# A change to a kernel

A Trainium2 kernel in raw Bass. Each change is traced through the code before it is run; then its result is given, and at the end why.

## The inputs

From the reference program:

~~~python
D_MODEL = 1024
BATCH = 1
SEQ = 512
DEPTH = 1
DEC_BATCH = 1
DEC_SEQ = 32
PAST_LEN = 512
CHUNK = 64
GLA_HEADS = 4
GLA_DV = D_MODEL // 2 // GLA_HEADS
GLA_DK = GLA_DV // 2
GLA_GATE_RANK = 16
GLA_TAU = 16.0
GLA_WIDTH = GLA_HEADS * GLA_DV
SWA_HEAD_DIM = 64
SWA_Q_HEADS = D_MODEL // 2 // SWA_HEAD_DIM
SWA_KV_HEADS = 2
SWA_GROUP = SWA_Q_HEADS // SWA_KV_HEADS
SWA_WIDTH = SWA_Q_HEADS * SWA_HEAD_DIM
WINDOW = 128
WINDOW_CHUNKS = WINDOW // CHUNK
MIX_WIDTH = GLA_WIDTH + SWA_WIDTH
N_GROUPS = 4
EXPERTS_PER_GROUP = 8
EXPERT_FF = 256
TOP_K_INNER = 2
DEEPNORM_ALPHA = (2.0 * DEPTH) ** 0.25
DEEPNORM_BETA = (8.0 * DEPTH) ** -0.25
LN_EPS = 1e-5
NEG_INF = -1e30
IN_SPLITS = (GLA_HEADS * GLA_DK, GLA_HEADS * GLA_DK, GLA_WIDTH, GLA_WIDTH, GLA_GATE_RANK,
             SWA_WIDTH, SWA_KV_HEADS * SWA_HEAD_DIM, SWA_KV_HEADS * SWA_HEAD_DIM)
IN_WIDTH = sum(IN_SPLITS)
kernel_name = "hymba_gla_swa_sink_hmoe_deepnorm_adaln_stream_step"
~~~

The reference program's inputs, by name, type and shape:

~~~text
x_prompt: float32 [1, 512, 1024]
x_sample: float32 [1, 32, 1024]
c_prompt: float32 [1, 1024]
c_sample: float32 [1, 1024]
state_gla: float32 [1, 1, 4, 64, 128]
cache_swa_k: float32 [1, 1, 128, 2, 64]
cache_swa_v: float32 [1, 1, 128, 2, 64]
ada_w: float32 [1, 1024, 6144]
ada_b: float32 [1, 6144]
w_in: float32 [1, 1024, 2320]
gla_a2_w: float32 [1, 16, 256]
gla_a2_b: float32 [1, 256]
gla_norm_w: float32 [1, 128]
swa_sinks: float32 [1, 8]
w_o: float32 [1, 1024, 1024]
ln1_g: float32 [1, 1024]
ln1_b: float32 [1, 1024]
router_g_w: float32 [1, 1024, 4]
router_g_b: float32 [1, 4]
router_e_w: float32 [1, 4, 1024, 8]
router_e_b: float32 [1, 4, 8]
moe_w_gate: float32 [1, 4, 8, 1024, 256]
moe_w_up: float32 [1, 4, 8, 1024, 256]
moe_w_down: float32 [1, 4, 8, 256, 1024]
ln2_g: float32 [1, 1024]
ln2_b: float32 [1, 1024]
~~~

## The kernel

This version passes the check below. Parts that the changes do not touch are left out, as marked.

~~~python
import concourse.bass as bass
from concourse import mybir
from contextlib import ExitStack
def hymba_stream_step(nc, x_prompt, x_sample, c_prompt, c_sample, state_gla, cache_swa_k, cache_swa_v,
                      ada_w, ada_b, w_in, gla_a2_w, gla_a2_b, gla_norm_w, swa_sinks, w_o, ln1_g, ln1_b,
                      router_g_w, router_g_b, router_e_w, router_e_b, moe_w_gate, moe_w_up, moe_w_down,
                      ln2_g, ln2_b,
                      y_prompt, y_sample, state_prompt, k_prompt, v_prompt, state_sample, k_sample, v_sample):
    f32, i32, bf16 = mybir.dt.float32, mybir.dt.int32, mybir.dt.bfloat16
    f32r = mybir.dt.float32r
    ALU = mybir.AluOpType
    ACT = mybir.ActivationFunctionType
    AX = mybir.AxisListType
    P = 128
    D = x_prompt.shape[2]
    KD = D // P
    LP, LS = x_prompt.shape[1], x_sample.shape[1]
    T = LP + LS
    NP = LP // P
    NT = NP + 1
    ROWS = [P] * NP + [LS]
    CH = 64
    NCH = LP // CH
    H, DK, DV = state_gla.shape[2:]
    HD = cache_swa_k.shape[4]
    NQ = swa_sinks.shape[1]
    WIN = cache_swa_k.shape[2]
    KW = WIN + P
    NG, NE = router_g_w.shape[2], router_e_w.shape[3]
    E = NG * NE
    FF = moe_w_gate.shape[4]
    NF = FF // P
    ALPHA = 2.0 ** 0.25
    EPS = 1e-5
    O_GQ, O_GK, O_GV, O_GR, O_GA = 0, H * DK, 2 * H * DK, 2 * H * DK + H * DV, 2 * H * DK + 2 * H * DV
    RANK = gla_a2_w.shape[1]
    O_SQ = O_GA + RANK
    O_SK = O_SQ + NQ * HD
    O_SV = O_SK + 2 * HD
    UC = 256
    C = 64
    PAIRS = 2 * T
    NOV = PAIRS // (C + 1)
    OVT = (T - 1) // C
    NBLK = E + NOV
    EMPTY = 4096
    R = 5
    HALF = D // 2
    mod_d = nc.dram_tensor("mod_scratch", [2, 6 * D], f32).ap()
    h2_d = nc.dram_tensor("h2_scratch", [2 * T, HALF], f32).ap()
    acc_d = nc.dram_tensor("sum_rows", [2 * T, HALF], f32).ap()
    def cols(w, c, n):
        return w[:, c:c + n].rearrange("(k p) n -> p k n", p=P)
    NR = 6
# ... lines 55 to 57 left out
    NA = 6 * D // UC
    LEAD = [0, 2, 1, 3]
    for p in LEAD:
        units += [("ada", 2 * p), ("ada", 2 * p + 1)]
    WIN_UNITS = ["gq", "gk", "sq0", "sq1", "kv", "gv0", "gv1", "gr0", "gr1"]
# ... lines 63 to 74 left out
    with ctx:
        def sb(name, shape, dt=f32):
            return ctx.enter_context(nc.sbuf_tensor(name, shape, dt))
        def sem(name):
            return ctx.enter_context(nc.semaphore(name))
        bank = [ctx.enter_context(nc.psum_tensor(f"bank{i}", [P, 512], f32)) for i in range(8)]
        def place_r(name, shape):
            with nc.sbuf_tensor(name, shape, f32r) as t:
                return t
# ... lines 84 to 94 left out
        S = sb("S", [P, NCH + 3, 2, DV])
# ... lines 96 to 104 left out
        shsc = sb("shsc", [P, 4 * KD])
        wga = sb("wga", [P, KD, RANK])
        a2w = sb("a2w", [RANK, H * DK])
        a2b = sb("a2b", [P, H * DK])
# ... lines 109 to 118 left out
        before = sb("before", [P, P])
# ... lines 120 to 145 left out
        def early_sb(name, shape):
            return early.enter_context(nc.sbuf_tensor(name, shape, f32))
        hL = place_r("h_low", [P, KD, T])
        areaA = early_sb("areaA", [P, KD, T])
        hT, mixT = areaA, areaA
        areaB = early_sb("areaB", [P, 8 * T * 2])
        GW = 2 * T
        def area_b(i, n=1):
            return areaB[:, i * GW:(i + n) * GW]
# ... lines 155 to 159 left out
        gv = areaC[:, 0:NT * H * DV].rearrange("p (j n) -> p j n", j=NT)
        wga_r = areaC_r[:, 9 * D:9 * D + 2 * KD * RANK].rearrange("p (i k n) -> p i k n", i=2, k=KD)
        wH = [ring_r[:, NR - 1, :], S_r[:, 2 * DV:2 * DV + KD * UC]]
        gt2st = areaC[0:98, 7 * D:7 * D + UC]
        grg = areaC[:, NT * 512:2 * NT * 512].rearrange("p (j n) -> p j n", j=NT)
        PT = areaC[:, 7 * D:9 * D].rearrange("p (h b q) -> p h b q", h=NQ, b=2)
# ... lines 166 to 197 left out
        pe_c, c_ex, cs_ready = sem("c_transposed"), sem("c_exp"), sem("cs_ready")
        pe_xt, xt_ev = sem("x_transposed"), sem("xT_evacuated")
        ada_ev, pe_sc, h_ready = sem("mod_evacuated"), sem("mod_transposed"), sem("h_ready")
        pe_t, t_ev = sem("proj_T_done"), sem("proj_T_evacuated")
# ... lines 202 to 234 left out
        sc_ready = sem("scale_shift_ready")
        h_high, h_low, ga_high = sem("h_high_parts"), sem("h_low_parts"), sem("ga_high")
        iw_h, iw_l = sem("proj_weights_high"), sem("proj_weights_low")
        s_gt1, s_gt2 = sem("gt1_rows"), sem("gt2_rows")
        block = ctx.enter_context(nc.Block())
        def tok(j):
            return slice(P * j, P * j + ROWS[j])
        def shift_of(k, b):
            return shsc[:, 2 * k + b:2 * k + b + 1]
        def scale_of(k, b):
            return shsc[:, 2 * (KD + k) + b:2 * (KD + k) + b + 1]
        def place(n):
            return n % NR1 if n < N0 else n % NR
        def slot(n):
            return ring[:, place(n), :]
# ... lines 250 to 264 left out
        NDMA = [len(unit_src(*u)) for u in units]
        def full_count(n):
            return sum(16 * NDMA[m] for m in range(n % NR1, n + 1, NR1))
# ... lines 268 to 271 left out
        SLOT_W = 3 * KD * UC
        def wslot(k):
            if k < 2:
                return ring[:, 3 * k:3 * k + 3, :].rearrange("p r n -> p (r n)")
            return late_w[:, (k - 2) * SLOT_W:(k - 1) * SLOT_W]
        def piece(k, r):
            return wslot(k)[:, r * KD * UC:(r + 1) * KD * UC]
        def expert_src(e, r):
            w = W3[r][0].rearrange("g e a b -> (g e) a b")
            w = w[e] if isinstance(e, int) else w[bass.ds(e, 1)].rearrange("o a b -> (o a) b")
            if r < 2:
                return w.rearrange("(h p k) n -> p h k n", h=2, p=P)
            return w.rearrange("(f p) n -> p f n", p=P)
        def slot_view(n, kd):
            return slot(n).rearrange("p (k n) -> p k n", k=kd)
        LAST = {"gq": (pe_t, 3), "gk": (pe_t, 5), "sq0": (pe_t, 7), "sq1": (pe_t, 9), "kv": (pe_tok, NT),
                "gv0": (pe_tok, 2 * NT), "gv1": (pe_tok, 3 * NT), "gr0": (pe_tok, 4 * NT), "gr1": (pe_tok, 5 * NT)}
        def turn_of(p):
            return LEAD.index(p) if p < len(LEAD) else p
        def freed(n):
            kind, u = units[n]
            if kind == "ada":
                return pe_mod, turn_of(u // 2) + 1
            if kind == "wo":
                return (wo_used, u + 1) if u < KD // 2 - 1 else (pe_y, NT)
            return LAST[kind]
        NPAIR1, NPAIR2, NPAIR = NA1 // 2, NA2 // 2, NA // 2
        ADA_STATE = {0: NPAIR1, 1: NPAIR1 + 1, 2: NPAIR1 + 2}
        ADA_GLA = {0: NPAIR1 + 3, 2: NPAIR1 + 4, 4: NPAIR1 + 5}
        assert ADA_GLA[4] == NPAIR2 - 1 and NPAIR - NPAIR2 == 2
        TOK = [(kind, j) for kind in ("kv", "gv0", "gv1", "gr0", "gr1") for j in range(NT)]
        def t_cut(tb):
            return LP if tb == 9 else T // 2
        SPLIT_AT = {-1: 6, 1: 7, 2: 8}
        places = [(j, f) for j in range(NT + 1) for f in range(4) if (j, f) not in ((0, 2), (0, 3), (NT, 0), (NT, 1))]
        TOK_AT = dict(zip(places, range(NT, len(TOK))))
        def at(base, step, i):
            return base if i is None else i * step + base
# ... lines 310 to 339 left out
            def load(e, k, r):
                dst = piece(k, r).rearrange("p (h k n) -> p h k n", h=2, k=4) if r < 2 else piece(k, r).rearrange("p (f n) -> p f n", f=NF)
                sp.dma_start(dst, expert_src(e, r)).then_inc(w_gu[k] if r < 2 else w_dn[k], 16)
# ... lines 343 to 382 left out
        NCONST, NSLOT = 24, 30
# ... lines 384 to 386 left out
            def link(ins):
                chain[0] += 1
                ins.then_inc(pl, 1)
                pool.wait_ge(pl, chain[0])
# ... lines 391 to 418 left out
                          allow_small_or_imprecise_dtypes=True))
            link(pool.iota(iof[:, :], pattern=[[1, C]], base=0, channel_multiplier=0, allow_small_or_imprecise_dtypes=True))
            link(pool.iota(thr[:, :], pattern=[[C, OVT]], base=C, channel_multiplier=0, allow_small_or_imprecise_dtypes=True))
            link(pool.memset(halfc[0:C, :], float(2 * EMPTY)))
            link(pool.memset(halfc[C:P, :], float(2 * EMPTY + 1)))
            link(pool.tensor_copy(before_b[:, :], before[:, :]))
            link(pool.memset(ones_b[:, :], 1.0))
            pool.wait_ge(tok_ev, NT)
            pool.dma_start(k_prompt[0, 0].rearrange("t h d -> t (h d)"), skt[:, 0, :]).then_inc(s_kv, 16)
            pool.dma_start(v_prompt[0, 0].rearrange("t h d -> t (h d)"), svt[:, NP - 1, :]).then_inc(s_kv, 16)
            for dst, old, new in ((k_sample, kc[LS:P, :], skt[0:LS, 1, :]), (v_sample, svt[LS:P, NP, :], svt[0:LS, NP + 1, :])):
                d = dst[0, 0].rearrange("t h d -> t (h d)")
                pool.dma_start(d[0:WIN - LS, :], old).then_inc(s_kv, 16)
                pool.dma_start(d[WIN - LS:WIN, :], new).then_inc(s_kv, 16)
            pool.wait_ge(pe_pv, NT)
            pool.memset(At[:, :, :, :], 0.0).then_inc(at_zero, 1)
            pool.wait_ge(s_ev, 4 * NT)
            pool.dma_start(ln2[:, 0, :], ln2_g.to_broadcast([P, D])).then_inc(s_ln2, 16)
            pool.dma_start(ln2[:, 1, :], ln2_b.to_broadcast([P, D])).then_inc(s_ln2, 16)
            pool.wait_ge(u_ev, NT)
            for dst, n in ((state_prompt, NCH), (state_sample, NCH + 2)):
                pool.dma_start(dst[0, 0].rearrange("(a h) k v -> (h k) a v", a=2), S[:, n, :, :]).then_inc(s_kv, 16)
            pool.wait_ge(s_kv, 16 * 8)
            def mod_rows(a, loaded):
                c = slice((a + 2) * D, (a + 3) * D)
                pool.dma_start(modP[a], mod_d[0:1, c].to_broadcast([P, D])).then_inc(loaded, 16)
                pool.dma_start(modS[a][0:LS, :], mod_d[1:2, c].to_broadcast([LS, D])).then_inc(loaded, 16)
            def store_mod(c, n, staged):
                for t in range(4):
                    dst = mod_d[:, c * D:(c + n) * D].rearrange("b (p t c) -> b p t c", t=4, c=P)[:, :, t, :]
                    pool.dma_start(dst, staged[32 * t:32 * t + 2, :].rearrange("b (p c) -> b p c", c=P)).then_inc(s_mod, 16)
            pool.wait_ge(ada_ev, NPAIR1 + 2)
            store_mod(2, 1, modst[:, 4 * P:6 * P])
            pool.wait_ge(s_mod, 64)
            mod_rows(0, s_gt1)
            pool.wait_ge(ada_ev, NPAIR2)
            store_mod(3, 2, modst[:, 6 * P:10 * P])
            pool.wait_ge(s_mod, 128)
            pool.wait_ge(pe_o, NT)
            mod_rows(1, s_modb)
            mod_rows(2, s_modb)
            pool.wait_ge(og_ready, NT)
            pool.dma_start(ln1[:, 0, :], ln1_g.to_broadcast([P, D])).then_inc(s_ln1, 16)
            pool.dma_start(ln1[:, 1, :], ln1_b.to_broadcast([P, D])).then_inc(s_ln1, 16)
            pool.wait_ge(gt2_ev, NPAIR - NPAIR2)
            store_mod(5, 1, gt2st)
            pool.wait_ge(pe_y, NT)
            pool.wait_ge(pe_rt, NT)
            pool.wait_ge(h2_st[0], 16 * ((NT + 1) // 2))
            pool.wait_ge(h2_st[1], 16 * (NT // 2))
            link(pool.memset(xg[:, :, :], 0.0))
            pool.wait_ge(s_mod, 192)
            for b in range(2):
                for h in range(2):
                    c = 5 * D + h * HALF
                    pool.dma_start(gtw[h * C:(h + 1) * C, b, :], mod_d[b:b + 1, c:c + HALF].to_broadcast([C, HALF])).then_inc(s_gt2, 16)
            pool.wait_ge(tbl_ready, 1)
            def gather(b, a):
                pool.indirect_dma_start(
                    out=xg[:, a, :], out_offset=None, in_=h2_d[:, :],
                    in_offset=bass.IndirectOffsetOnAxis(ap=srci[:, b:b + 1], axis=0),
                    bounds_check=2 * T - 1, oob_is_err=False).then_inc(s_g[a], 16)
            def scatter(b, a):
                pool.wait_ge(y_ev2, b + 1)
                if b == 0:
                    pool.wait_ge(s_acc, 16 * NT)
                else:
                    pool.wait_ge(s_sc[1 - a], 16 * ((b + 1) // 2))
                pool.indirect_dma_start(
                    out=acc_d[:, :], out_offset=bass.IndirectOffsetOnAxis(ap=srci[:, b:b + 1], axis=0),
                    in_=ye[:, a, :], in_offset=None,
                    bounds_check=2 * T - 1, oob_is_err=False, compute_op=ALU.add).then_inc(s_sc[a], 16)
            gather(0, 0)
            gather(1, 1)
            pool.wait_ge(ov_ready, 1)
            pairs = pool.value_load(ovi[0:1, 0:1], min_val=0, max_val=NOV // 2)
            for e in range(E + 2):
                if e < E:
                    pool.wait_ge(pe_xe, e + 1)
                    gather(e + 2, e % 2)
                if e >= 2:
                    scatter(e - 2, e % 2)
            for i in range(NOV // 2):
                with pool.If(pairs > i):
                    for b in (E + 2 * i, E + 2 * i + 1):
                        if b + 2 < NBLK:
                            pool.wait_ge(pe_xe, b + 1)
                            gather(b + 2, b % 2)
                    for b in (E + 2 * i, E + 2 * i + 1):
                        scatter(b, b % 2)
            for a in range(2):
                pool.wait_ge(s_g[a], 16 * (E // 2) + 16)
        @block.scalar
        def _(act):
            chain = [0]
            def link(ins):
                chain[0] += 1
                ins.then_inc(ac, 1)
                act.wait_ge(ac, chain[0])
            act.wait_ge(pl, NCONST)
            act.wait_ge(pe_c, 1)
            act.activation(cx[:, :], bank[0][:, 0:2 * KD], ACT.Exp, scale=-1.0).then_inc(c_ex, 1)
            act.dma_start(wga[:, :, :], cols(w_in[0], O_GA, RANK)).then_inc(s_misc, 16)
            act.dma_start(a2w[:, :], gla_a2_w[0]).then_inc(s_misc, 16)
            act.dma_start(a2b[:, :], gla_a2_b.to_broadcast([P, H * DK])).then_inc(s_misc, 16)
            act.dma_start(nw[:, :], gla_norm_w.to_broadcast([P, DV])).then_inc(s_misc, 16)
            act.dma_start(sinks[:, :], swa_sinks.to_broadcast([P, NQ])).then_inc(s_misc, 16)
            act.dma_start(kc[:, :], cache_swa_k[0, 0].rearrange("t h d -> t (h d)")).then_inc(s_kc, 16)
            act.dma_start(svt[:, NP, :], cache_swa_v[0, 0].rearrange("t h d -> t (h d)")).then_inc(s_misc, 16)
            act.dma_start(S[:, NCH + 1, :, :], state_gla[0, 0].rearrange("(a h) k v -> (h k) a v", a=2)).then_inc(s_misc, 16)
            for q in range(2 * NT):
                j, half = q // 2, q % 2
                act.wait_ge(pe_xt, q + 1)
                r = ROWS[j]
                act.activation(hT[:, 4 * half:4 * half + 4, tok(j)],
                               bank[1 + q % 2][:, 0:4 * r].rearrange("p (k t) -> p k t", k=4), ACT.Copy).then_inc(xt_ev, 1)
            dests = [gaT] + [gq[:, 0], gq[:, 1], gk[:, 0], gk[:, 1]] + [sqT[:, i] for i in range(4)] + [skT]
            def evac_t(tb):
                act.wait_ge(pe_t, tb + 1)
                d = dests[tb]
                m = RANK if tb == 0 else P
                s = DK ** -0.5 if tb in (1, 2) else 1.0
                c = t_cut(tb)
                off = c + (WIN if tb == 9 else 0)
                act.activation(d[0:m, 0:c], bank[1 + tb % 2][0:m, 0:c], ACT.Copy, scale=s).then_inc(t_ev, 1)
                act.activation(d[0:m, off:off + T - c], bank[5 + tb % 2][0:m, 0:T - c], ACT.Copy, scale=s).then_inc(t_ev, 1)
            act.wait_ge(s_misc, 16 * 7)
            act.activation(wga_r[:, 0, :, :], wga[:, :, :], ACT.Copy).then_inc(ga_high, 1)
            for k in range(KD):
                act.wait_ge(sc_ready, k // 4 + 1)
                act.activation(hH[:, k, 0:LP], hT[:, k, 0:LP], ACT.Identity, scale=scale_of(k, 0), bias=shift_of(k, 0))
                act.activation(hH[:, k, LP:T], hT[:, k, LP:T], ACT.Identity, scale=scale_of(k, 1), bias=shift_of(k, 1)).then_inc(h_high, 1)
            def high_unit(q):
                n = NA1 + q
                act.wait_ge(full[place(n)], full_count(n))
                if q >= 2:
                    act.wait_ge(*freed(n - 2))
                act.activation(wH[q % 2], slot(n), ACT.Copy).then_inc(iw_h, 1)
            high_unit(0)
            high_unit(1)
            for tb in range(3):
                evac_t(tb)
            high_unit(2)
            evac_t(3)
            act.wait_ge(z_abs, 1)
            link(act.activation(zt, zt, ACT.Exp, scale=-1.0))
            act.activation(zt, zt, ACT.Ln, bias=1.0).then_inc(z_ln, 1)
            evac_t(4)
            high_unit(3)
            evac_t(5)
            evac_t(6)
            high_unit(4)
            act.wait_ge(b_ready, 2)
            act.activation(eb, bc, ACT.Exp).then_inc(e_ready, 1)
            act.activation(ebn, bc, ACT.Exp, scale=-1.0).then_inc(e_ready, 1)
            act.activation(ed, ed, ACT.Exp).then_inc(e_ready, 1)
            evac_t(7)
            evac_t(8)
            high_unit(5)
            evac_t(9)
            act.wait_ge(pe_t, 11)
            act.activation(skT[:, LP:LP + WIN], bank[1][:, 0:WIN], ACT.Copy).then_inc(t_ev, 1)
            def win(j):
                return (P, KW) if j == 0 else (0, KW) if j < NP else (0, WIN + LS)
            def probs(j):
                r = ROWS[j]
                lo, hi = win(j)
                act.wait_ge(m_ready, j + 1)
                c = 16 + 32 * (j % 2)
                for h in range(NQ):
                    sc = Ssc[j % 2][0:r, h, 0:hi - lo]
                    act.activation(sc, sc, ACT.Exp, bias=small[0:r, c + 8 + h:c + 9 + h],
                                   accum_out=small[0:r, c + 16 + h:c + 17 + h]).then_inc(p_exp, 1)
                act.activation(small[0:r, c + 24:c + 32], small[0:r, c + 24:c + 32], ACT.Exp).then_inc(p_exp, 1)
            def evac_pt(j):
                r = ROWS[j]
                nb = 1 if j == 0 else 2
                for f in range(4):
                    act.wait_ge(pe_pt, 4 * j + f + 1)
                    if f == 0:
                        act.wait_ge(pe_pv, j)
                    src = bank[5 + f % 2][:, 0:2 * nb * r].rearrange("p (h b q) -> p h b q", h=2, b=nb)
                    if j < NP:
                        act.activation(PT[:, 2 * f:2 * f + 2, 0:nb, 0:r], src, ACT.Copy).then_inc(pt_ev, 1)
                    else:
                        link(act.activation(PT[:, 2 * f:2 * f + 2, 0, 0:r], src[:, :, 0, :], ACT.Copy))
                        act.activation(PT[0:LS, 2 * f:2 * f + 2, 1, 0:r], src[0:LS, :, 1, :], ACT.Copy).then_inc(pt_ev, 1)
            def evac_pv(j):
                act.wait_ge(pe_pv, j + 1)
                act.activation(mixS[:, :, tok(j)], bank[7][:, 0:4 * ROWS[j]].rearrange("p (k t) -> p k t", k=4),
                               ACT.Copy).then_inc(pv_ev, 1)
            high_unit(SPLIT_AT[-1])
            for j in range(NT + 1):
                if j >= 1:
                    evac_pt(j - 1)
                if j < NT:
                    probs(j)
                if j >= 1:
                    evac_pv(j - 1)
                if j in SPLIT_AT:
                    high_unit(SPLIT_AT[j])
            for j in range(NT):
                act.wait_ge(pe_kd, j + 1)
                if j >= 2:
                    act.wait_ge(pe_u, j - 1)
                act.activation(kdT[0:ROWS[j], j % 2, :], bank[0][0:ROWS[j], 0:2 * P], ACT.Copy).then_inc(kd_ev, 1)
            def mix_stats(j):
                r = ROWS[j]
                act.wait_ge(pe_o, j + 1)
                if j >= 2:
                    act.wait_ge(og_ready, j - 1)
                o4 = osb[0:r, j % 2, :].rearrange("p (a b v) -> p a b v", a=2, b=2)
                for par in range(2):
                    act.activation(o4[:, :, par, :], bank[3 + par][0:r, 0:2 * DV].rearrange("p (a v) -> p a v", a=2),
                                   ACT.Copy).then_inc(o_ev, 1)
                act.wait_ge(o_ev, 2 * (j + 1))
                for h in range(H):
                    link(act.activation(gex[0:r, j % 2, h * DV:(h + 1) * DV], osb[0:r, j % 2, h * DV:(h + 1) * DV], ACT.Square,
                                        accum_out=small[0:r, 8 * (j % 2) + h:8 * (j % 2) + h + 1]))
                ss = small[0:r, 8 * (j % 2):8 * (j % 2) + H]
                link(act.activation(ss, ss, ACT.Ln, scale=1.0 / DV, bias=epst[0:r, 0:1]))
                link(act.activation(ss, ss, ACT.Exp, scale=-0.5))
                act.wait_ge(tok_ev, 25)
                act.activation(gex[0:r, j % 2, :], grg[0:r, j, :], ACT.Exp, scale=-1.0).then_inc(o_sq, 1)
            def evac_og(j):
                act.wait_ge(pe_og, j + 1)
                act.activation(mixT[:, 0:4, tok(j)], bank[5][:, 0:4 * ROWS[j]].rearrange("p (k t) -> p k t", k=4),
                               ACT.Copy).then_inc(mg_ev, 1)
            for j in range(NT + 3):
                if j >= 3:
                    evac_og(j - 3)
                if 1 <= j <= NT:
                    mix_stats(j - 1)
            def rstd(j):
                act.wait_ge(v_ready, j + 1)
                v = stat[0:ROWS[j], j % 2, 13:14]
                link(act.activation(v, v, ACT.Ln, bias=epst[0:ROWS[j], 0:1]))
                act.activation(v, v, ACT.Exp, scale=-0.5).then_inc(v_ln, 1)
            def evac_h2(j):
                r = ROWS[j]
                act.wait_ge(h2_ready, j + 1)
                act.dma_start(h2_d.rearrange("(t h) n -> t (h n)", h=2)[P * j:P * j + r, :], h2[0:r, j % 2, :]).then_inc(h2_st[j % 2], 16)
                for half in range(2):
                    act.wait_ge(pe_ht, 2 * j + half + 1)
                    if half == 0:
                        act.wait_ge(pe_rt, j)
                    act.activation(h2Tt[:, 4 * half:4 * half + 4, 0:r],
                                   bank[5 + half][:, 0:4 * r].rearrange("p (k t) -> p k t", k=4), ACT.Copy).then_inc(ht_ev, 1)
            def evac_gt2(i):
                act.wait_ge(pe_mod, NPAIR2 + i + 1)
                act.activation(gt2st[:, i * P:(i + 1) * P], bank[3 + i % 2][0:98, 0:P], ACT.Copy).then_inc(gt2_ev, 1)
            def scale_x(j):
                r = ROWS[j]
                x = x_tok[0:r, j, :]
                act.activation(x, x, ACT.Copy, scale=ALPHA).then_inc(x_al, 1)
                act.wait_ge(x_al, j + 1)
                act.dma_start(acc_d.rearrange("(t h) n -> t (h n)", h=2)[P * j:P * j + r, :], x).then_inc(s_acc, 16)
            for j in range(NT + 1):
                if j >= 1:
                    evac_h2(j - 1)
                if j < NT:
# ... lines 680 to 687 left out
            def silu(a, w, used):
                act.wait_ge(*used)
                act.activation(sgl[:, a, :], bank[2 + a][:, 0:P], ACT.Silu).then_inc(sg_done, 1)
            def evac_hT(a, w):
                act.wait_ge(pe_hT, w)
                act.activation(hT2[:, a, :], bank[4][:, 0:P], ACT.Copy).then_inc(hT_ev, 1)
# ... lines 694 to 714 left out
        def _(pe):
# ... lines 716 to 721 left out
            def wait_unit(n):
                pe.wait_ge(full[place(n)], full_count(n))
# ... lines 724 to 740 left out
            for q in range(2 * NT):
                j, half = q // 2, q % 2
                r = ROWS[j]
                if q >= 2:
                    pe.wait_ge(xt_ev, q - 1)
                for k in range(4):
                    kk = 4 * half + k
# ... lines 748 to 758 left out
            PARTS = ((0, 0), (0, 1), (1, 0))
            hHL = (hH, hL)
            def unit_parts(q):
                return wH[q % 2].rearrange("p (k n) -> p k n", k=KD), ring_r[:, place(NA1 + q), :].rearrange("p (k n) -> p k n", k=KD)
            def proj_t(tb, w, cs):
# ... lines 764 to 766 left out
                for bk, ts in ((1, slice(0, t_cut(tb))), (5, slice(t_cut(tb), T))):
                    for ph, pw in PARTS:
                        for k in range(KD):
                            if tb == 0 and bk == 1:
                                if ph + pw == 0:
                                    pe.wait_ge(h_high, k + 1)
                                elif pw == 1:
                                    pe.wait_ge(h_low, 1)
                                else:
                                    pe.wait_ge(h_low, k + 2)
                            mm = pe.matmul(bank[bk + tb % 2][0:m, 0:ts.stop - ts.start], w[pw][:, k, cs], hHL[ph][:, k, ts],
                                           start=(ph + pw == 0 and k == 0), stop=(ph == 1 and k == KD - 1))
                return mm
            pe.wait_ge(s_misc, 16 * 7)
            proj_t(0, (wga_r[:, 0, :, :], wga_r[:, 1, :, :]), slice(0, RANK)).then_inc(pe_t, 1)
            tb = 1
            for q, kind in enumerate(("gq", "gk")):
# ... lines 784 to 826 left out
            def fill(j, f):
                if (j, f) in TOK_AT:
                    proj_tok(TOK_AT[(j, f)])
# ... lines 830 to 844 left out
            def key_blocks(j):
                return [(0, P)] if j == 0 else [(0, P), (P, P)] if j < NP else [(0, P), (P, LS)]
            def pt(j, fs):
                r = ROWS[j]
                pe.wait_ge(p_ready, j + 1)
                nb = len(key_blocks(j))
                for f in fs:
                    if 4 * j + f >= 2:
                        pe.wait_ge(pt_ev, 4 * j + f - 1)
                    for h in range(2):
                        for b, (kb, kn) in enumerate(key_blocks(j)):
                            c = (h * nb + b) * r
                            mm = pe.transpose(bank[5 + f % 2][0:kn, c:c + r], Ssc[j % 2][0:r, 2 * f + h, kb:kb + kn], ident[0:r, 0:r])
                    mm.then_inc(pe_pt, 1)
            def pv(j):
                r = ROWS[j]
                pe.wait_ge(pt_ev, 4 * (j + 1))
                if j >= 1:
                    pe.wait_ge(pv_ev, j)
                tiles = [0] if j == 0 else [j - 1, j] if j < NP else [NP, NP + 1]
                for i in range(4):
                    for g in range(2):
                        for b, (kb, kn) in enumerate(key_blocks(j)):
                            mm = pe.matmul(bank[7][g * HD:(g + 1) * HD, i * r:(i + 1) * r], svt[0:kn, tiles[b], g * HD:(g + 1) * HD],
                                           PT[0:kn, 4 * g + i, b, 0:r], start=(b == 0), stop=(b == len(tiles) - 1))
                mm.then_inc(pe_pv, 1)
# ... lines 871 to 913 left out
            def gla_scores(j):
                r = ROWS[j]
                if j >= 1:
                    pe.wait_ge(a_ev, j)
                for par in range(2):
                    q0 = par * DK
                    for a in range(2):
                        for up in range(2):
                            ks, qs = (ebn, eb) if up == 0 else (bc, gq)
                            mm = pe.matmul(bank[1 + par][0:r, (2 * up + a) * P:(2 * up + a) * P + r],
                                           ks[q0:q0 + DK, a, tok(j)], qs[q0:q0 + DK, a, tok(j)], start=True, stop=True)
                mm.then_inc(pe_a, 1)
# ... lines 926 to 944 left out
            def gla_turn(j):
                r = ROWS[j]
                pe.wait_ge(og_ready, j + 1)
                if j >= 1:
                    pe.wait_ge(mg_ev, j)
                for k in range(4):
                    mm = pe.transpose(bank[5][:, k * r:(k + 1) * r], og[0:r, k * P:(k + 1) * P], ident[0:r, 0:r])
                mm.then_inc(pe_og, 1)
# ... lines 953 to 999 left out
                pe.wait_ge(ht_ev, 2 * (j + 1))
                if j >= 1:
                    pe.wait_ge(rt_ev, j)
                for k in range(KD):
                    mm = pe.matmul(bank[7][0:r, 0:NG + E], h2Tt[:, k, 0:r], rw[:, k, :], start=(k == 0), stop=(k == KD - 1))
                mm.then_inc(pe_rt, 1)
            pe.wait_ge(s_misc2, 16 * (NG + 3))
            for j in range(1, NT):
                out_proj(j)
                if j == 1:
                    pe.wait_ge(mg_ev, NT)
                route(j - 1)
            pe.wait_ge(y_ev, 2 * (NT - 1))
            ada(NPAIR2, 3)
            route(NT - 1)
            ada(NPAIR2 + 1, 4)
            pe.wait_ge(oh_ready, 1)
            pe.wait_ge(pl, NSLOT)
            ranks = bank[0][:, 0:NT * E].rearrange("p (j e) -> p j e", j=NT)
            pe.matmul(bank[0][:, 0:NT * E], before_b[:, :], picks[:, :, :].rearrange("p j e -> p (j e)"), start=True, stop=False)
            for i in range(NT - 1):
                mm = pe.matmul(ranks[:, i + 1:NT, :], ones_b[:, :], picks[:, i:i + 1, :].broadcast_to([P, NT - 1 - i, E]),
                               start=False, stop=(i == NT - 2))
            for i in range(NT):
                mm = pe.matmul(bank[1][0:E, 0:1], picks[0:ROWS[i], i, :], ones_b[0:ROWS[i], 0:1], start=(i == 0), stop=(i == NT - 1))
            mm.then_inc(pe_rank, 1)
            pe.wait_ge(extra_ready, 1)
            pe.matmul(bank[2][:, 0:E + 1], extra[:, 0:1].to_broadcast([E, P]), before[0:E, 0:E + 1],
                      start=True, stop=True).then_inc(pe_start, 1)
            pe.wait_ge(hot_ready, 1)
            for k in range(2):
                for j in range(NT):
                    i = k * NT + j
                    for half in range(2):
                        mm = pe.matmul(bank[7][half * C:(half + 1) * C, 0:NBLK], rank_hot[0:ROWS[j], i, :], block_hot[0:ROWS[j], i, :],
                                       start=(i == 0), stop=(i == 2 * NT - 1))
            mm.then_inc(pe_tbl, 1)
            pe.wait_ge(hotw_ready, 1)
            for kind, js in enumerate((range(NP), range(NP, NT))):
                for half in range(2):
                    todo = [(k, j) for k in range(2) for j in js]
                    for k, j in todo:
                        mm = pe.matmul(bank[5 + kind][half * C:(half + 1) * C, 0:NBLK], rank_hot[0:ROWS[j], k * NT + j, :],
                                       weight_hot[0:ROWS[j], k * NT + j, :], start=((k, j) == todo[0]), stop=((k, j) == todo[-1]))
            mm.then_inc(pe_wtb, 1)
            def turn_x(a, gw, free):
                pe.wait_ge(s_g[a], gw)
                if free is not None:
                    pe.wait_ge(xe_ev, free)
                for k in range(4):
                    mm = pe.transpose(bank[a][:, k * P:(k + 1) * P],
                                      xg[:, a, :].rearrange("p (n k) -> p k n", k=4)[:, k, :], ident[:, :])
                mm.then_inc(pe_xe, 1)
            def gate_up(a, k, loaded, rows, hid_free):
                pe.wait_ge(w_gu[k], loaded)
                pe.wait_ge(xe_ev, rows)
                if hid_free is not None:
                    pe.wait_ge(hid_done, hid_free)
                w = wslot(k)[:, 0:2 * KD * UC].rearrange("p (g k f n) -> p k f g n", g=2, k=KD, f=2)
                for kk in range(KD):
                    h = kk // 4
                    x = xT[:, a, kk % 4, h * C:(h + 1) * C]
                    for f in range(2):
                        mm = pe.matmul(bank[2 + a][f * C:(f + 1) * C, 0:2 * P], x, w[:, kk, f, :, :],
                                       start=(kk == 0), stop=(kk == KD - 1))
                mm.then_inc(pe_gu[k], 1)
            def turn_h(a, ready, free):
                pe.wait_ge(hid_done, ready)
                if free is not None:
                    pe.wait_ge(hT_ev, free)
                pe.transpose(bank[4][:, 0:P], hid[:, a, :], ident[:, :]).then_inc(pe_hT, 1)
            def down(a, k, loaded, turned, free):
                pe.wait_ge(w_dn[k], loaded)
                pe.wait_ge(hT_ev, turned)
                if free is not None:
                    pe.wait_ge(y_ev2, free)
                w = piece(k, 2).rearrange("p (f n) -> p f n", f=NF)
                for f in range(NF):
                    for c in range(2):
                        mm = pe.matmul(bank[5 + a][c * C:(c + 1) * C, :], hT2[:, a, f * C:(f + 1) * C],
                                       w[:, f, c * HALF:(c + 1) * HALF], start=(f == 0), stop=(f == NF - 1))
                mm.then_inc(pe_dn[k], 1)
            pe.wait_ge(tbl_ready, 1)
            pe.wait_ge(wsl_ready, 2)
            turn_x(0, 16, None)
            for e in range(E + 1):
                if e < E:
                    gate_up(e % 2, e % R, 32 * (e // R + 1), e + 1, e - 1 if e >= 2 else None)
                if e >= 1:
                    turn_h((e - 1) % 2, e, e - 1 if e >= 2 else None)
                if e + 1 < E:
                    turn_x((e + 1) % 2, 16 * ((e + 1) // 2 + 1), e if e >= 1 else None)
                if e >= 1:
                    b = e - 1
                    down(b % 2, b % R, 16 * (b // R + 1), b + 1, b - 1 if b >= 2 else None)
            pe.wait_ge(ov_ready, 1)
            pairs = pe.value_load(ovi[0:1, 0:1], min_val=0, max_val=NOV // 2)
            for i in range(NOV // 2):
                with pe.If(pairs > i):
                    for b in (E + 2 * i, E + 2 * i + 1):
                        turn_x(b % 2, 16 * (b // 2 + 1), b - 1)
                    for b in (E + 2 * i, E + 2 * i + 1):
                        gate_up(b % 2, b % R, 32 * (b // R + 1), b + 1, b - 1)
                    for b in (E + 2 * i, E + 2 * i + 1):
                        turn_h(b % 2, b + 1, b)
                        down(b % 2, b % R, 16 * (b // R + 1), b + 1, b - 1)
        @block.vector
        def _(dve):
            chain = [0]
            def link(ins):
                chain[0] += 1
                ins.then_inc(dv, 1)
                dve.wait_ge(dv, chain[0])
            def bcast(ap, shape):
                return ap.broadcast_to(shape)
            dve.wait_ge(pl, NCONST)
            link(dve.scalar_tensor_tensor(dist[:, :], dist[:, :], -1.0, dist[:, :], ALU.mult, ALU.max))
            link(dve.memset(dist[0:CH, WIN + CH:KW], 1e32))
            link(dve.memset(dist[CH:P, 0:CH], 1e32))
            for h in range(NQ):
                dve.tensor_scalar(biasH[:, h, :], dist[:, :], -(2.0 ** (-(8.0 / NQ) * (h + 1))), None, ALU.mult)
            dve.wait_ge(c_ex, 1)
            link(dve.tensor_scalar(cx[:, :], cx[:, :], 1.0, None, ALU.add))
            link(dve.reciprocal(cx[:, :], cx[:, :]))
            dve.tensor_tensor(csT[:, :], bank[0][:, 0:2 * KD], cx[:, :], ALU.mult).then_inc(cs_ready, 1)
            def mod_evac(p, bk):
                dve.wait_ge(pe_mod, turn_of(p) + 1)
                for t in range(4):
                    ev = dve.tensor_copy(modst[32 * t:32 * t + 2, p * P:(p + 1) * P], bank[bk][32 * t:32 * t + 2, 0:P])
                ev.then_inc(ada_ev, 1)
            dve.wait_ge(ga_high, 1)
            dve.tensor_tensor(wga_r[:, 1, :, :], wga[:, :, :], wga_r[:, 0, :, :].bitcast(f32), ALU.subtract).then_inc(h_low, 1)
            for i in range(2):
                mod_evac(LEAD[2 * i], 3)
                mod_evac(LEAD[2 * i + 1], 4)
                dve.wait_ge(pe_sc, i + 1)
                link(dve.tensor_copy(shsc[:, KD * i:KD * (i + 1)], bank[0][:, 32 + 8 * i:40 + 8 * i]))
                dve.tensor_scalar(shsc[:, 2 * KD + KD * i:2 * KD + KD * (i + 1)], bank[0][:, 48 + 8 * i:56 + 8 * i], 1.0, None,
                                  ALU.add).then_inc(sc_ready, 1)
                dve.wait_ge(sc_ready, i + 1)
                dve.wait_ge(xt_ev, 2 * NT)
                for k in range(4 * i, 4 * i + 4):
                    dve.wait_ge(h_high, k + 1)
                    for b, cs in ((0, slice(0, LP)), (1, slice(LP, T))):
                        dve.tensor_scalar(hT[:, k, cs], hT[:, k, cs], scale_of(k, b), shift_of(k, b), ALU.mult, ALU.add).then_inc(h_ready, 1)
                    dve.wait_ge(h_ready, 2 * (k + 1))
                    dve.tensor_tensor(hL[:, k, :], hT[:, k, :], hH[:, k, :].bitcast(f32), ALU.subtract).then_inc(h_low, 1)
            def low_unit(q):
                dve.wait_ge(iw_h, q + 1)
                dve.tensor_tensor(ring_r[:, place(NA1 + q), :], slot(NA1 + q), wH[q % 2].bitcast(f32), ALU.subtract).then_inc(iw_l, 1)
            low_unit(0)
            low_unit(1)
            dve.wait_ge(s_misc, 16 * 7)
            for j in range(NT):
                r = ROWS[j]
                dve.wait_ge(pe_z, j + 1)
                dve.tensor_tensor(z[0:r, j, :], bank[7 if j % 2 == 0 else 0][0:r, 0:H * DK], a2b[0:r, :], ALU.add).then_inc(z_ev, 1)
            low_unit(2)
            dve.wait_ge(z_ev, NT)
            dve.scalar_tensor_tensor(zt, z, -1.0, z, ALU.mult, ALU.max).then_inc(z_abs, 1)
            dve.wait_ge(z_ln, 1)
            dve.scalar_tensor_tensor(z, z, 0.0, zt, ALU.min, ALU.subtract).then_inc(l_ready, 1)
            for j in range(NT):
                r = ROWS[j]
                dve.wait_ge(pe_z, NT + j + 1)
                dve.tensor_copy(bc[:, :, tok(j)], bank[7 if j % 2 == 0 else 0][:, 0:2 * r].rearrange("p (a t) -> p a t", a=2)).then_inc(z_ev, 1)
            low_unit(3)
            dve.wait_ge(z_ev, 2 * NT)
            for a in range(2):
                bp = bc[:, a, 0:LP].rearrange("p (n t) -> p n t", t=CH)
                link(dve.tensor_tensor(ed[:, a, 0:LP].rearrange("p (n t) -> p n t", t=CH),
                                       bcast(bp[:, :, CH - 1:CH], [P, NCH, CH]), bp, ALU.subtract))
                dve.tensor_tensor(ed[:, a, LP:T], bcast(bc[:, a, T - 1:T], [P, LS]), bc[:, a, LP:T], ALU.subtract).then_inc(b_ready, 1)
            low_unit(4)
            dve.wait_ge(e_ready, 3)
            dve.wait_ge(t_ev, 10)
            for a in range(2):
                dve.tensor_copy(gend[:, a, 0:NCH], eb[:, a, 0:LP].rearrange("p (n t) -> p n t", t=CH)[:, :, CH - 1])
                link(dve.tensor_copy(gend[:, a, NCH:NCH + 1], eb[:, a, T - 1:T]))
            link(dve.tensor_tensor(bc, gk, eb, ALU.mult))
            link(dve.tensor_tensor(eb, gq, eb, ALU.mult))
            link(dve.tensor_tensor(gq, gq, ebn, ALU.mult))
            link(dve.tensor_tensor(ebn, gk, ebn, ALU.mult))
            dve.tensor_tensor(ed, gk, ed, ALU.mult).then_inc(gla_ready, 1)
            def evac_tok(m):
                kind, j = TOK[m]
                r = ROWS[j]
                dve.wait_ge(pe_tok, m + 1)
                src = bank[3 + m % 2]
                if kind == "kv":
                    i = NP + 1 if j == NP else j
                    if j >= NP - 1:
                        link(dve.tensor_copy(skt[0:r, j - NP + 1, :], src[0:r, 0:2 * HD]))
                        dve.tensor_copy(svt[0:r, i, :], src[0:r, 2 * HD:4 * HD]).then_inc(tok_ev, 1)
                    else:
                        dve.tensor_copy(svt[0:r, i, :], src[0:r, 0:2 * HD]).then_inc(tok_ev, 1)
                else:
                    dst = gv if kind in ("gv0", "gv1") else grg
                    c = UC * int(kind[-1])
                    dve.tensor_copy(dst[0:r, j, c:c + UC], src[0:r, 0:UC]).then_inc(tok_ev, 1)
            def fill(j, f):
                if (j, f) in TOK_AT:
                    evac_tok(TOK_AT[(j, f)])
            low_unit(5)
            for m in range(NT):
                evac_tok(m)
            def stats_of(j):
                return (small[0:ROWS[j], 16 + 32 * (j % 2) + 8 * i:24 + 32 * (j % 2) + 8 * i] for i in range(4))
            def key_window(j):
                return (P, KW) if j == 0 else (0, KW) if j < NP else (0, WIN + LS)
            def scores(j, g):
                r = ROWS[j]
                w0, w1 = key_window(j)
                n = w1 - w0
                sc = Ssc[j % 2]
                if j >= 2 and g == 0:
                    dve.wait_ge(pe_pt, 4 * (j - 1))
                for par in range(2):
                    dve.wait_ge(pe_qk, 4 * j + 2 * g + par + 1)
                    h0 = 4 * par + 2 * g
                    dve.scalar_tensor_tensor(sc[0:r, h0:h0 + 2, 0:n],
                                             bank[1 + par][0:r, :].rearrange("p (a n) -> p a n", a=2)[:, :, 0:n],
                                             HD ** -0.5, biasH[0:r, h0:h0 + 2, w0:w1], ALU.mult, ALU.add).then_inc(s_ev, 1)
            def maxima(j):
                r = ROWS[j]
                w0, w1 = key_window(j)
                dve.wait_ge(s_ev, 4 * (j + 1))
                mx, nm, rsum, es = stats_of(j)
                link(dve.tensor_reduce(mx, Ssc[j % 2][0:r, :, 0:w1 - w0], AX.X, ALU.max))
                link(dve.tensor_tensor(mx, mx, sinks[0:r, :], ALU.max))
                link(dve.tensor_tensor(es, sinks[0:r, :], mx, ALU.subtract))
                dve.tensor_scalar(nm, mx, -1.0, None, ALU.mult).then_inc(m_ready, 1)
            def normalise(j):
                r = ROWS[j]
                n = P if j == 0 else KW if j < NP else WIN + LS
                mx, nm, rsum, es = stats_of(j)
                sc = Ssc[j % 2][0:r, :, 0:n]
                dve.wait_ge(p_exp, (NQ + 1) * (j + 1))
                link(dve.tensor_tensor(rsum, rsum, es, ALU.add))
                link(dve.reciprocal(rsum, rsum))
                dve.tensor_tensor(sc, sc, bcast(rsum.unsqueeze(2), [r, NQ, n]), ALU.mult).then_inc(p_ready, 1)
            low_unit(SPLIT_AT[-1])
            for j in range(NT + 1):
                if j < NT:
                    scores(j, 0)
                fill(j, 0)
                if j < NT:
                    scores(j, 1)
                if j >= 1:
                    normalise(j - 1)
                fill(j, 1)
                if j < NT:
                    maxima(j)
                fill(j, 2)
                fill(j, 3)
                if j in SPLIT_AT:
                    low_unit(SPLIT_AT[j])
            for j in range(NT):
                if j in ADA_STATE:
                    mod_evac(ADA_STATE[j], 3 + ADA_STATE[j] % 2)
                dve.wait_ge(pe_u, j + 1)
                for c in range(2 if j < NP else 1):
                    n = 2 * j + c
                    s0, s1 = (n, n + 1) if j < NP else (NCH + 1, NCH + 2)
                    for a in range(2):
                        last = dve.scalar_tensor_tensor(S[:, s1, a, :], S[:, s0, a, :], gend[:, a, n:n + 1],
                                                        bank[6 + c][:, a * DV:(a + 1) * DV], ALU.mult, ALU.add)
                        if a == 0 or c == 0 and j < NP:
                            link(last)
                        else:
                            last.then_inc(u_ev, 1)
# ... lines 1271 to 1309 left out
            def ln_stats(x, j, done):
                r = ROWS[j]
                st = stat[0:r, j % 2, :]
                link(dve.bn_stats(st[:, 0:6], x[:, 0:512]))
                link(dve.bn_stats(st[:, 6:12], x[:, 512:D]))
                dve.bn_aggr(st[:, 12:14], st[:, 0:12]).then_inc(done, 1)
            def ln_finish(x, j, rows):
                r = ROWS[j]
                st = stat[0:r, j % 2, :]
                link(dve.tensor_scalar(x, x, st[:, 12:13], st[:, 13:14], ALU.subtract, ALU.mult))
                link(dve.tensor_tensor(x, x, rows[0:r, 0, :], ALU.mult))
            def logits(j):
                r = ROWS[j]
                dve.wait_ge(pe_rt, j + 1)
                dve.tensor_tensor(lg[0:r, j, :], bank[7][0:r, 0:NG + E], rb[0:r, :], ALU.add).then_inc(rt_ev, 1)
            def residual(j):
                r = ROWS[j]
                md = modP if j < NP else modS
                x = x_tok[0:r, j, :]
                dve.wait_ge(pe_y, j + 1)
                for half in range(2):
                    c = slice(512 * half, 512 * (half + 1))
                    dve.tensor_tensor(ytmp[0:r, c], bank[1 + 2 * (j % 2) + half][0:r, :], md[0][0:r, c], ALU.mult).then_inc(y_ev, 1)
                dve.wait_ge(y_ev, 2 * (j + 1))
                link(dve.scalar_tensor_tensor(x, x, ALPHA, ytmp[0:r, :], ALU.mult, ALU.add))
                ln_stats(x, j, v_ready)
# ... lines 1336 to 1358 left out
            def q5(i):
                return rt[:, i, :].rearrange("p (j e) -> p j e", j=NT)
            def q4(i):
                return rt[:, i, 0:NT * NG].rearrange("p (j e) -> p j e", j=NT)
            def over(i, shape):
                return bcast(rs[:, i, :].unsqueeze(2), shape)
            def first_max(v, mxi, eq, out, n, shape):
                link(dve.tensor_tensor(eq, v, over(mxi, shape), ALU.is_equal))
                link(dve.tensor_tensor(eq, eq, bcast(iow[:, 0:n].unsqueeze(1), shape), ALU.mult))
                link(dve.tensor_reduce(rs[:, 9, :], eq, AX.X, ALU.max))
                link(dve.tensor_tensor(out, eq, over(9, shape), ALU.is_equal))
            dve.wait_ge(rt_ev, NT)
            link(dve.tensor_reduce(rs[:, 0, :], g, AX.X, ALU.max))
            link(dve.tensor_tensor(q4(0), g, over(0, R4), ALU.subtract))
            first_max(g, 0, q4(1), q4(2), NG, R4)
            link(dve.tensor_scalar(q4(2), q4(2), 1e30, -1e30, ALU.mult, ALU.add))
# ... lines 1375 to 1381 left out
            dve.tensor_tensor(picks[:, :, :], q5(4), q5(5), ALU.add).then_inc(oh_ready, 1)
            dve.tensor_tensor(rs[:, 5, :], rs[:, 4, :], rs[:, 3, :], ALU.subtract).then_inc(r_ex0, 1)
            dve.wait_ge(pl, NSLOT)
            I2 = 2 * NT
# ... lines 1386 to 1388 left out
            def pick(i):
                return pk[:, i, :]
            def wide(i, n):
                return bcast(pick(i).unsqueeze(2), [P, I2, n])
            def tile_over(ap, n):
                return bcast(ap.unsqueeze(1), [P, I2, n])
# ... lines 1395 to 1410 left out
            link(dve.scalar_tensor_tensor(pick(4), pick(4), float(E - 1), pick(2), ALU.add, ALU.add))
            link(dve.tensor_tensor(pick(4), pick(4), pick(0), ALU.subtract))
            link(dve.scalar_tensor_tensor(pick(4), pick(2), 1.0, pick(4), ALU.is_ge, ALU.mult))
            link(dve.tensor_tensor(pick(4), pick(4), pick(0), ALU.add))
# ... lines 1415 to 1440 left out
            def evac_x(a, turned, free):
                dve.wait_ge(pe_xe, turned)
                if free is not None:
                    dve.wait_ge(*free)
                dve.tensor_copy(xT[:, a, :, :], bank[a][:, :].rearrange("p (k n) -> p k n", k=4)).then_inc(xe_ev, 1)
            def hidden(a, ready, free):
                dve.wait_ge(sg_done, ready)
                if free is not None:
                    dve.wait_ge(pe_hT, free)
                dve.tensor_tensor(hid[:, a, :], bank[2 + a][:, P:2 * P], sgl[:, a, :], ALU.mult).then_inc(hid_done, 1)
            def gated_rows(b, free):
                a = b % 2
                dve.wait_ge(pe_dn[b % R], b // R + 1)
                if free is not None:
                    dve.wait_ge(s_sc[a], free)
                if b >= 1:
                    dve.wait_ge(y_ev2, b)
                y = bank[5 + a][:, :]
                dve.scalar_tensor_tensor(yt[:, :], y, wsl[:, 0, b:b + 1], gtw[:, 0, :], ALU.mult, ALU.mult).then_inc(y_part, 1)
                dve.scalar_tensor_tensor(ye[:, a, :], y, wsl[:, 1, b:b + 1], gtw[:, 1, :], ALU.mult, ALU.mult).then_inc(y_part, 1)
                dve.wait_ge(y_part, 2 * (b + 1))
                dve.tensor_tensor(ye[:, a, :], ye[:, a, :], yt[:, :], ALU.add).then_inc(y_ev2, 1)
            def gate_up_done(b):
                return pe_gu[b % R], b // R + 1
# ... lines 1465 to 1486 left out
            def spread(j):
                x = x_tok[0:ROWS[j], j, :]
                st = stat[0:ROWS[j], j % 2, :]
                dve.wait_ge(s_fin[j], 16)
                link(dve.bn_stats(st[:, 0:6], x[:, 0:512]))
                link(dve.bn_stats(st[:, 6:12], x[:, 512:D]))
                link(dve.bn_aggr(st[:, 12:14], st[:, 0:12]))
                link(dve.tensor_scalar(st[:, 13:14], st[:, 13:14], EPS, None, ALU.add))
                dve.reciprocal(st[:, 13:14], st[:, 13:14]).then_inc(f_v, 1)
            def normalised(j):
                x = x_tok[0:ROWS[j], j, :]
                st = stat[0:ROWS[j], j % 2, :]
                link(dve.scalar_tensor_tensor(x, x, st[:, 12:13], ln2[0:ROWS[j], 0, :], ALU.subtract, ALU.mult))
                dve.wait_ge(f_l, j + 1)
                dve.scalar_tensor_tensor(x, x, st[:, 13:14], ln2[0:ROWS[j], 1, :], ALU.mult, ALU.add).then_inc(f_o, 1)
# ... lines 1502 to 1508 left out
_INS = ["x_prompt", "x_sample", "c_prompt", "c_sample", "state_gla", "cache_swa_k", "cache_swa_v",
# ... lines 1510 to 1512 left out
_OUTS = [(1, 512, 1024), (1, 32, 1024), (1, 1, 4, 64, 128), (1, 1, 128, 2, 64), (1, 1, 128, 2, 64),
         (1, 1, 4, 64, 128), (1, 1, 128, 2, 64), (1, 1, 128, 2, 64)]
def kernel(**inputs):
# ... lines 1516 to 1521 left out
    for name in _INS:
        a = _np.ascontiguousarray(inputs[name])
        arrays[f"in_{name}_dram"] = a
        args.append(nc.dram_tensor(f"in_{name}_dram", a.shape, _mybir.dt.from_np(a.dtype), kind="ExternalInput").ap())
    for i, shape in enumerate(_OUTS):
        args.append(nc.dram_tensor(f"out_{i}_dram", shape, _mybir.dt.float32, kind="ExternalOutput").ap())
# ... lines 1528 to 1531 left out
~~~

## The check

Each version is built for the chip and then run in the instruction-level simulator with its race detector on. The run must end, and the outputs must be finite and agree with the reference within bounds. A version can fail by a data race, a semaphore race, a deadlock, NaN or inf, wrong values, a read of memory that it has not written, or a refusal by the build. The simulator fills memory that was never written with NaN and refuses most reads of bytes that still belong to an earlier tile.

## Change 1, to the kernel above

~~~diff
--- before.py
+++ after.py
@@ -1127,8 +1127,6 @@
                 for t in range(4):
                     ev = dve.tensor_copy(modst[32 * t:32 * t + 2, p * P:(p + 1) * P], bank[bk][32 * t:32 * t + 2, 0:P])
                 ev.then_inc(ada_ev, 1)
-            dve.wait_ge(ga_high, 1)
-            dve.tensor_tensor(wga_r[:, 1, :, :], wga[:, :, :], wga_r[:, 0, :, :].bitcast(f32), ALU.subtract).then_inc(h_low, 1)
             for i in range(2):
                 mod_evac(LEAD[2 * i], 3)
                 mod_evac(LEAD[2 * i + 1], 4)
@@ -1137,6 +1135,9 @@
                 dve.tensor_scalar(shsc[:, 2 * KD + KD * i:2 * KD + KD * (i + 1)], bank[0][:, 48 + 8 * i:56 + 8 * i], 1.0, None,
                                   ALU.add).then_inc(sc_ready, 1)
                 dve.wait_ge(sc_ready, i + 1)
+                if i == 0:
+                    dve.wait_ge(ga_high, 1)
+                    dve.tensor_tensor(wga_r[:, 1, :, :], wga[:, :, :], wga_r[:, 0, :, :].bitcast(f32), ALU.subtract).then_inc(h_low, 1)
                 dve.wait_ge(xt_ev, 2 * NT)
                 for k in range(4 * i, 4 * i + 4):
                     dve.wait_ge(h_high, k + 1)
~~~

### Trace

1. Hunks.
- Hunk 1 removes `dve.wait_ge(ga_high, 1)` and the subtract into `wga_r[:, 1, :, :]` (reads `wga`, `wga_r[:, 0]`, increments `h_low`) from before the `for i in range(2)` loop.
- Hunk 2 puts the same two lines in trip i = 0, after `dve.wait_ge(sc_ready, i + 1)` and before `dve.wait_ge(xt_ev, 2 * NT)`. Operands, shapes and banks are unchanged.

2. Constants. P = 128, KD = 8, NP = 4, NT = 5, T = 544, RANK = 16. `wga_r` covers `areaC_r` columns 9216 to 9472: part 0 is the first 128, part 1 the next 128.

3. New VectorE order, trip 0: `mod_evac(0, 3)` waits pe_mod ≥ 1; `mod_evac(2, 4)` waits pe_mod ≥ 2; pe_sc ≥ 1; two `shsc` writes; sc_ready ≥ 1; ga_high ≥ 1; the subtract; xt_ev ≥ 10; the k loop 0..3. Trip 1 skips the block and runs k = 4..7.

4. Inputs of the subtract. Are they written before it reads? ScalarE runs `act.wait_ge(s_misc, 16 * 7)` and then copies `wga` into `wga_r[:, 0]` with `.then_inc(ga_high, 1)`. Seven printed DMAs increment `s_misc` (wga, a2w, a2b, nw, sinks, svt, S; `kc` uses `s_kc`), so 112 is the full count. The moved `dve.wait_ge(ga_high, 1)` still stands directly before the subtract and covers both reads.

5. Does ga_high now close a cycle? Its producer waits on pl, pe_c, pe_xt 1..10 and s_misc. ScalarE's first wait on VectorE's sc_ready comes after the ga_high increment, at k = 0. Every wait on the new VectorE path existed before; only the ga_high wait moved later. A new cycle needs something before that point to depend on `h_low` ≥ 1 or on the removed wait. The printed `h_low` waits are in `proj_t` with tb = 0. These come after `pe.wait_ge(h_high, 1)`, which needs sc_ready ≥ 1, which VectorE raises just before the moved block. After that the block needs only ga_high, already raised before h_high. No loop forms.

6. `h_low` counts. Increments: the subtract gives 1, k = 0 gives 2, k = 3 gives 5, k = 7 gives 9. PE waits: part (0,1) waits ≥ 1 and reads `w[1]` = `wga_r[:, 1]`; part (1,0) waits ≥ k + 2, so 2, 5 and 9 for those k. Can the `hL` write of k = 0 supply the value 1? It is preceded by `dve.wait_ge(h_ready, 2)`, raised by two later VectorE instructions. The Trainium skill, "PSUM — Partial Sum Buffer", states that the VectorE queue is strict FIFO. All increments come from that one queue, and the subtract is still the first of them, so each value keeps its meaning.

7. Waits that left the front of the loop. Before, ga_high ≥ 1 ordered both `mod_evac` calls and the `shsc` writes after ScalarE's ten `hT` evacuations and the `wga` copy. What do these instructions touch? `mod_evac` reads bank[3] and bank[4] and writes `modst` columns 0:128 and 256:384. The evacuations read bank[1] and bank[2] and write `hT` in `areaA`. Different banks, so no engine pair meets on one bank there.

8. bank[0]. ScalarE reads columns 0:16 for `cx`; VectorE reads 32:40 and 48:56 for `shsc`. The same skill page warns that two engines collide on a bank and quadrant even at disjoint columns, reads included. `dve.wait_ge(c_ex, 1)` stands earlier and orders that ScalarE read first. PE's write of those columns is covered by pe_sc ≥ 1. ScalarE's next bank[0] read is `kdT`, far behind h_high.

9. Can PE now run ahead? `ada_ev` and sc_ready may rise earlier. ScalarE reads `shsc` only behind its sc_ready wait and after its own evacuations. VectorE's in-place update of `hT` still waits xt_ev ≥ 10 and h_high ≥ k + 1. The placement of `modst` and the bodies of `ada` and the pe_sc producer are left out. The printed PE code uses bank[1] and bank[2] again only in `proj_t`, behind h_high ≥ 1, which follows the evacuations on ScalarE's queue.

10. Neighbours and writer order. Before the subtract is the `shsc` write, finished by the sc_ready wait. After it come `hT` updates, in another tensor. Other users of `areaC`: `PT` ends at column 9216, `grg` spans 2560 to 5120, `gt2st` starts at 7168; none of these three reaches `wga_r`. ScalarE's concurrent activations touch `hH`, `hT`, `shsc`, not part 1. The instruction itself is unaltered, with both inputs starting at partition 0, and no space is added.

11. Weighing. The printed lines show no cycle, no miscount and no unordered pair. The riskiest access is PE's read of `wga_r[:, 1]`, now written later; `pe.wait_ge(h_low, 1)` closes it, and `dve.wait_ge(ga_high, 1)` closes the subtract's reads. The remaining risk lies in the unprinted `ada` and `modst` lines. The version is expected to pass.

Verdict before the run: it passes the check (chance of passing: 90 in 100).

### Result

The version failed with a data race.

~~~text
RaceCondition: Single-core race (core 0)
READ(areaA) without proper synchronization with prior op WRITE(areaA) which is Activation instruction #18, but this READ is only synchronized with Activation instructions through #17.
Prior Instruction I-1307 : ACT Activation wait:S[x_transposed]>=9 out=[dt.float32@areaA_set+512:[[4352, 128], [544, 4], [1, 32]]] in=[dt.float32@bank1_set:[[512, 128], [1, 128]], 0, 1, 0] func=ActivationFunctionType.Copy  update:S[xT_evacuated]++1
Current Instruction I-1314 : ACT Activation out=[dt.float32r@h_high_set+512:[[4352, 128], [1, 32]]] in=[dt.float32@areaA_set+512:[[4352, 128], [1, 32]], dt.float32@shsc_set+1:[[32, 128], [1, 1]], dt.float32@shsc_set+17:[[32, 128], [1, 1]], 0] func=ActivationFunctionType.Identity  update:S[h_high_parts]++1
Prior Instruction Traceback:
  File 
~~~

## Trying a fix

The message pairs two ScalarE instructions. The prior one is the hT evacuation q = 8, which waits x_transposed ≥ 9 and writes k 0..3, columns 512:544, of areaA. The current one is the hH Identity for k = 0, reading columns 512:544. Its proof reaches only ScalarE's #17, evacuation q = 7, which PE waited for before q = 9; #18 is q = 8. Formerly VectorE waited ga_high, raised after all ten evacuations, before raising sc_ready, so ScalarE's sc_ready wait also proved its own writes complete. Moving `dve.wait_ge(ga_high, 1)` behind sc_ready removed that. Reads for k = 1..3 share the gap; k ≥ 4 has VectorE's xt_ev wait. ScalarE needs its own xt_ev ≥ 10 wait before the k loop, which leaves the moved block in place.

~~~diff
--- before.py
+++ after.py
@@ -545,4 +545,5 @@
             act.wait_ge(s_misc, 16 * 7)
             act.activation(wga_r[:, 0, :, :], wga[:, :, :], ACT.Copy).then_inc(ga_high, 1)
+            act.wait_ge(xt_ev, 2 * NT)
             for k in range(KD):
                 act.wait_ge(sc_ready, k // 4 + 1)
~~~

The wait counts exactly the ten evacuation increments, all issued earlier on ScalarE, so it closes the hT reads of both LP:T and 0:LP without a cycle. It stands after the ga_high increment, so the moved subtract can still start. No count or space changes. A left-out ada or modst line that leaned on the old early ga_high wait could still show a second race, but the printed lines reveal none. Chance of passing: 90 in 100.

The patched version passed the check.

The pass confirms that one ScalarE wait on `xt_ev` is enough for the checker with the moved block in place; it was not run on a chip. It cures the fault at its only printed reader before VectorE's own `xt_ev` wait. The forecast's "both LP:T and 0:LP" is too wide: for k = 0..3, 0:LP comes from q ≤ 7, already proven. ScalarE's reads of `hT` again wait for all ten evacuations, as they did through `sc_ready` before the change, while VectorE's `ga_high` wait stays in its later place.

## Why change 1 failed

The rule that decides the case: in the checker a ScalarE read of what ScalarE itself wrote needs a wait or an explicit drain that covers the write, and queue order alone is not enough. Before the change, `sc_ready` carried that proof, because VectorE raised it only behind its `ga_high` wait.

Harm on a chip is unsettled. The Trainium skill, "VectorE: DVE Perf Modes", measures stale reads between consecutive same-engine instructions and says one intervening DVE op removes them. Here three ScalarE activations and three waits (`pe_xt`, `s_misc`, `sc_ready`) intervene.

The trace in hindsight. Step 9 went wrong: "ScalarE reads `shsc` only behind its sc_ready wait and after its own evacuations." It took queue order for completion and never asked what ordered ScalarE's read of `hT`.

Step 7 noted that ga_high had "ordered both `mod_evac` calls and the `shsc` writes after ScalarE's ten `hT` evacuations". It then checked only what those VectorE instructions touch, not what `sc_ready` passed on to its waiter. Step 11's "no unordered pair" is therefore false, and so is its claim that the remaining risk lay in the unprinted `ada` and `modst` lines: both instructions of the message are printed. The patched version passed with one wait added on ScalarE, so no second fault lay behind this one in the check.

The counts in steps 2, 4 and 6 and the `areaC` ranges in step 10 hold. Step 9's claim that the printed PE code uses bank[1] and bank[2] "again only in `proj_t`" is too wide: `gla_scores`, the rank matmuls, `turn_x` and `gate_up` use them too, but later in PE's order, so this did not cause the race.

To carry over. When a wait moves behind an increment on the same engine, list every waiter of that incremented semaphore and check what each one reads next that the moved wait used to order. Include an engine's reads of its own earlier writes, which queue order alone does not cover in the checker.
